# A change to a kernel

A Trainium2 kernel in Tile for eight cores. Each change is traced through the code before it is run; then its result is given, and at the end why.

## The inputs

From the reference program:

~~~python
D_MODEL = 1024
BATCH = 1
SEQ = 1024
DEPTH = 1
GRID_W = 64
CTX_LEN = 256
D_MIX = D_MODEL
ML_HEADS = 4
ML_HEAD_DIM = 128
ML_WIDTH = ML_HEADS * ML_HEAD_DIM
HG_HEADS = 4
HG_HEAD_DIM = 128
HG_WIDTH = HG_HEADS * HG_HEAD_DIM
ML_COLS = 4 * ML_WIDTH + 4 * ML_HEADS
HG_COLS = 5 * HG_WIDTH
IN_COLS = ML_COLS + HG_COLS
CONV_W = 3
D_FF = 2816
ML_CHUNK = 64
HG_CHUNK = 32
N_MOD = 6
EPS = 1e-6
kernel_name = "hybrid_mlstm_hgrn2_convffn_prefix_block"
F32 = jnp.float32
_drawn_inputs = setup_float32
def setup_float32(seed: int = 0) -> dict:
    key = jax.random.key(0)
    ks = jax.random.split(key, 24)
    nrm = lambda k, shape, s: jax.random.normal(k, shape, F32) * s
    L, D = DEPTH, D_MODEL
    gate_b = jnp.concatenate([
        nrm(ks[8], (L, ML_HEADS), 0.1),
        jnp.linspace(3.0, 6.0, ML_HEADS, dtype=F32)[None] + nrm(ks[9], (L, ML_HEADS), 0.1),
        nrm(ks[10], (L, ML_HEADS), 0.1),
        jnp.linspace(3.0, 6.0, ML_HEADS, dtype=F32)[None] + nrm(ks[11], (L, ML_HEADS), 0.1)], axis=-1)
    return {
        "x": nrm(ks[0], (BATCH, SEQ, D), 1.0),
        "c": nrm(ks[1], (BATCH, D), 1.0),
        "ctx": nrm(ks[2], (BATCH, CTX_LEN, D), 1.0),
        "c_ctx": nrm(ks[3], (D,), 1.0),
        "w_mod": nrm(ks[4], (L, D, N_MOD * D), D ** -0.5),
        "b_mod": nrm(ks[5], (L, N_MOD * D), 0.02),
        "norm1_w": 1.0 + nrm(ks[6], (L, D), 0.05),
        "w_in": nrm(ks[7], (L, D, IN_COLS), D ** -0.5),
        "mlstm_gate_b": gate_b,
        "mlstm_conv_w": nrm(ks[12], (L, CONV_W, CONV_W, 2 * ML_WIDTH), 1.0 / CONV_W),
        "mlstm_norm_w": 1.0 + nrm(ks[13], (L, ML_WIDTH), 0.05),
        "hgrn_lb_logits": nrm(ks[14], (2, L + 1, HG_WIDTH), 0.1),
        "hgrn_norm_w": 1.0 + nrm(ks[15], (L, HG_WIDTH), 0.05),
        "w_out": nrm(ks[16], (L, D_MIX, D), D_MIX ** -0.5),
        "norm2_w": 1.0 + nrm(ks[17], (L, D), 0.05),
        "w_up": nrm(ks[18], (L, D, 2 * D_FF), D ** -0.5),
        "ffn_conv_w": nrm(ks[19], (L, CONV_W, CONV_W, 2 * D_FF), 1.0 / CONV_W),
        "w_down": nrm(ks[20], (L, D_FF, D), D_FF ** -0.5),
        "final_norm_w": 1.0 + nrm(ks[21], (D,), 0.05),
    }
def setup_float32(seed=0):
    import zlib
    import numpy as np
    out = dict(_drawn_inputs(seed))
    spreads = {}
    factors = {'ctx': 3.131,
     'norm1_w': 2.676,
     'mlstm_norm_w': 13.486,
     'hgrn_lb_logits': 8.0,
     'hgrn_norm_w': 3.017,
     'norm2_w': 4.051}
    for name, (base, spread) in spreads.items():
        noise = np.random.default_rng([zlib.crc32(name.encode()), seed]).standard_normal(out[name].shape)
        drawn = base * np.exp(spread * noise) if base else spread * noise
        out[name] = __import__('jax').numpy.asarray(drawn.astype(out[name].dtype))
    for name, factor in factors.items():
        out[name] = (out[name] * factor).astype(out[name].dtype)
    return out
def setup_inputs():
    return {k: jnp.asarray(v).astype(jnp.bfloat16) for k, v in setup_float32(0).items()}
~~~

## The kernel

This version passes the check below. Parts that the changes do not touch are left out, as marked.

~~~python
import math
from concourse import mybir
import concourse.bass as bass
from concourse.kernels.custom_comms.operand import DstId, remote_transfer
from concourse.libnrt import PhysicalAddress, get_dma_mask_from_physical, logical_to_physical_core_id
BF = mybir.dt.bfloat16
F32 = mybir.dt.float32
U8 = mybir.dt.uint8
AF = mybir.ActivationFunctionType
ALU = mybir.AluOpType
AX = mybir.AxisListType
G = [list(range(8))]
EPS = 1e-6
LNS = math.log(128.0 ** -0.5)
SC = 128.0 ** -0.5
def input_shard_spec():
    return {}
def kernel(tc, ins, outs):
    nc = tc.nc
    pid = nc.partition_id()
    head = pid % 4
    typ = pid // 4
    def a2a(dst, src, pat):
        with tc.collective(replica_groups=G, shared_outs=[dst], sems=1) as cc:
            inc = cc.remote_dma_broadcast_einops(dst, src, remote_sem=cc.sems[0], rearrange=pat)
            cc.wait_inc(cc.sems[0], inc, acquire=[dst])
    def ag(dst, src, pat):
        with tc.collective(replica_groups=G, shared_outs=[dst], sems=1) as cc:
            inc = cc.remote_dma_broadcast_einops(dst, src, remote_sem=cc.sems[0], repeat=pat)
            cc.wait_inc(cc.sems[0], inc, acquire=[dst])
    def multi(pairs, kind, pat):
        with tc.collective(replica_groups=G, shared_outs=[d for d, _ in pairs], sems=len(pairs)) as cc:
            incs = [cc.remote_dma_broadcast_einops(d, s_, remote_sem=cc.sems[i], **{kind: pat}) for i, (d, s_) in enumerate(pairs)]
            for i, (d, _) in enumerate(pairs):
                cc.wait_inc(cc.sems[i], incs[i], acquire=[d])
# ... lines 36 to 48 left out
    def after(later, first):
        tc.add_manual_dep(later.ins, first.ins.name, mybir.DependencyInfo(mybir.DependencyClass.Sync, mybir.DependencyReason.DATA), reason="load order")
    mm = nc.tensor.matmul
    act = nc.scalar.activation
    V = nc.vector
    P = nc.gpsimd
    PE, ACT, DVE, POOL = mybir.EngineType.PE, mybir.EngineType.Activation, mybir.EngineType.DVE, mybir.EngineType.Pool
    LNEXP, SILU, EXP = "natural_log_exp_and_others", "silu_and_others", "exp_and_others"
    def table(name):
        nc.scalar.preload_act_table_set(name)
# ... lines 59 to 64 left out
    with es:
# ... lines 66 to 68 left out
        def ps(shape, dt=F32):
            return psp.tile(shape, dt, tag="ps", name="ps")
        def sb(shape, dt, name, tag=None):
            return pool.tile(shape, dt, name=name, tag=tag or name)
        def asel(out, in_, pattern, base, cm, op=ALU.is_ge, fill=0.0):
            P.affine_select(out=out, in_=in_, pattern=pattern, base=base, channel_multiplier=cm, compare_op=op, fill=fill)
# ... lines 75 to 107 left out
        HT = sb([128, 2, 8, 512], BF, "HT")
# ... lines 109 to 124 left out
        with tc.manual_schedule(engines={PE, ACT, DVE}):
# ... lines 126 to 158 left out
            for q in range(4):
                for i in range(2):
                    dt = 2 * q + i
                    o_ = snd[:, q // 2, 256 * (q % 2) + 128 * i:256 * (q % 2) + 128 * i + 128]
                    if q % 2 == 0:
                        act(out=o_, in_=pst[q][:, i, :], func=AF.Identity, scale=am[:, dt, 0:1], bias=mod1[:, dt, 0:1])
                    else:
                        V.tensor_scalar(out=o_, in0=pst[q][:, i, :], scalar1=am[:, dt, 0:1], scalar2=mod1[:, dt, 0:1], op0=ALU.mult, op1=ALU.add)
# ... lines 167 to 169 left out
        after(nc.sync.dma_start(out=wA[:, :, 0:128], in_=w_in[:, :, bass.ds(offA, 128)]), imod)
        after(nc.sync.dma_start(out=wA[:, :, 128:144], in_=w_in[:, :, 2048:2064]), imod)
# ... lines 172 to 201 left out
        mod2 = modg2[:].rearrange("p r j -> p (r j)")
        def mod2_mv():
            psm2 = ps([128, 4])
            for j in range(4):
                for k in range(8):
                    mm(psm2[:, j:j + 1], wmod2[:, k, j * 128:(j + 1) * 128], sc[:, 0, k:k + 1], start=(k == 0), stop=(k == 7))
            V.tensor_tensor(out=modl2[:], in0=psm2[:], in1=cols[:, 16:20], op=ALU.add)
        xT = sb([128, 8, 128], BF, "xT", tag="snd")
        def pre_tr(copy):
            pxt = ps([128, 8, 128], BF)
            for dt in range(8):
                nc.tensor.transpose(pxt[:, dt, :], xa[:, 128 * dt:128 * dt + 128], idb[:])
            copy(out=xT[:], in_=pxt[:])
            pf = ps([128, 2, 3, 10], BF)
            for ab in range(2):
                for j in range(3):
                    n_ = 128 if j < 2 else 96
                    nc.tensor.transpose(pf[0:n_, ab, j, 0:9], frow[:, ab, 128 * j:128 * j + n_], idb[0:9, 0:9])
            copy(out=fcw[:, :, 0:2], in_=pf[:, :, 0:2, 0:9])
            copy(out=fcw[0:96, :, 2], in_=pf[0:96, :, 2, 0:9])
# ... lines 222 to 227 left out
        def lat(p, h, i):
            return HT[:, p, 4 * h:4 * h + 4, 128 * i:128 * i + 128]
        def proj_ctx(w, evac):
            pc = ps([128, 8, 32])
            for k in range(8):
                mm(pc[:], w(k), HTc[:, k], start=(k == 0), stop=(k == 7))
            evac(pc[:].rearrange("p a b -> p (a b)"), -1)
        def proj_half(w, h, evac):
            pl = ps([128, 4, 128])
            for k in range(8):
                mm(pl[:], w(k), lat(k // 4, h, k % 4), start=(k == 0), stop=(k == 7))
            evac(pl[:].rearrange("p a b -> p (a b)"), h)
        def proj(w, with_ctx, evac):
            pl = [ps([128, 4, 128]) for _ in range(2)]
            for p in range(2):
                for h in range(2):
                    for i in range(4):
                        k = 4 * p + i
                        mm(pl[h][:], w(k), lat(p, h, i), start=(k == 0), stop=(k == 7))
            for h in range(2):
                evac(pl[h][:].rearrange("p a b -> p (a b)"), h)
            if with_ctx:
                proj_ctx(w, evac)
        def tokproj(w, c, n):
            pv = ps([128, n])
            for k in range(8):
                if c < 2:
                    lh = HTc[:, k, 4 * c:4 * c + 4, :].rearrange("p a b -> p (a b)")
                else:
                    lh = HT[:, k // 4, c - 2, 128 * (k % 4):128 * (k % 4) + 128]
                mm(pv[:], lh, w[:, k, 0:n], start=(k == 0), stop=(k == 7))
            return pv
        def seg(h):
            return slice(0, 256) if h < 0 else slice(256 + 512 * h, 768 + 512 * h)
        def finish(hs, gw, scale, lnsc):
            n = len(hs)
            l0 = hs[0][0]
            hss = pool.tile([128, n], F32, name="hss", bufs=3)
            jk = pool.tile([128, 128], BF, name="jk", bufs=2)
            mx = pool.tile([128, n, 128], BF, name="mx", bufs=3)
            for i, (_, h_) in enumerate(hs):
                act(out=jk[:], in_=h_, func=AF.Square, scale=scale, accum_out=hss[:, i:i + 1])
            act(out=hss[:], in_=hss[:], func=AF.Ln, scale=1.0 / 128, bias=epst[:])
            if lnsc is None:
                act(out=hss[:], in_=hss[:], func=AF.Exp, scale=-0.5)
            else:
                act(out=hss[:], in_=hss[:], func=AF.Exp, scale=-0.5, bias=lnsc)
            for i, (l, h_) in enumerate(hs):
                V.scalar_tensor_tensor(out=mx[:, i, :], in0=h_, scalar=hss[:, i:i + 1], in1=gw[:, l, :], op0=ALU.mult, op1=ALU.mult)
            def transpose():
                pt = ps([128, n, 128], BF)
                for i in range(n):
                    nc.tensor.transpose(pt[:, i, :], mx[:, i, :], idb[:])
                V.tensor_copy(out=sout[:, l0:l0 + n, :], in_=pt[:])
            return transpose
        def border(t, rows_, cols_):
            P.memset(t[:, 0:1, :], 0.0)
            P.memset(t[:, rows_ - 1:rows_, :], 0.0)
            P.memset(t[:, :, 0:1], 0.0)
            P.memset(t[:, :, cols_ - 1:cols_], 0.0)
        def mlstm():
# ... lines 289 to 309 left out
            PT = (3, 4, 5, 7, 2)
            dg = sb([128, 2, 5, 128], BF, "dg")
            table(LNEXP)
            gt = sb([128, 10, 16], F32, "gt")
            def evv(pv, c):
                V.tensor_tensor(out=gt[:, c, :], in0=pv[:, 128:144], in1=gb[:], op=ALU.add)
                act(out=vall[:, c, 0:128], in_=pv[:, 0:128], func=AF.Copy)
            pvs = [ps([128, 144]) for _ in range(6)]
            for p in range(2):
# ... lines 319 to 333 left out
            for t_, o_ in ((fg, 4), (ig, 0)):
                V.tensor_copy(out=t_[:, 0, :].unsqueeze(2), in_=gt[:, :, bass.ds(o_ + head, 1)])
                V.tensor_copy(out=t_[:, 1, 1::-1].unsqueeze(2), in_=gt[:, 0:2, bass.ds(8 + o_ + head, 1)])
                V.tensor_copy(out=t_[:, 1, 9:1:-1].unsqueeze(2), in_=gt[:, 2:10, bass.ds(8 + o_ + head, 1)])
            def evpad(pad):
                def f(p, h):
                    if h < 0:
                        act(out=cpad[:, 1:257], in_=p, func=AF.Copy)
                    else:
                        act(out=pad[:, 1 + 8 * h:9 + 8 * h, 1:65], in_=p.rearrange("p (a b) -> p a b", b=64), func=AF.Copy)
                return f
            qT = sb([128, 1024], BF, "qT")
            kT = sb([128, 1280], BF, "kT")
            ac = [sb([128, 16, 64], F32, f"ac{i}") for i in range(2)]
            pad2 = (kpad, qpad)
            w9 = lambda i, t: cwc[:, i, t:t + 1]
            vw = lambda i, t: pad2[i][:, t // 3:t // 3 + 16, t % 3:t % 3 + 64]
            def cbegin(i, ts):
                P.tensor_scalar(out=ac[i][:], in0=vw(i, 0), scalar1=w9(i, 0), scalar2=0.0, op0=ALU.mult, op1=ALU.add)
                for t in ts:
                    b_ = base.tile([128, 16, 64], F32, name="acb", tag="wmod1") if t == 2 else sb([128, 16, 64], F32, "acb2")
                    act(out=b_[:], in_=vw(i, t), func=AF.Copy, scale=w9(i, t))
                    P.tensor_tensor(out=ac[i][:], in0=ac[i][:], in1=b_[:], op=ALU.add)
            def ctaps(i, ts):
                for t in ts:
                    if i == 0 and t == 0:
                        V.tensor_scalar(out=ac[i][:], in0=vw(i, t), scalar1=w9(i, t), scalar2=None, op0=ALU.mult)
                        continue
                    V.scalar_tensor_tensor(out=ac[i][:], in0=vw(i, t), scalar=w9(i, t), in1=ac[i][:], op0=ALU.mult, op1=ALU.add)
            pcx = {}
            def conv(i, h):
                if h < 0:
                    pck = ps([128, 256])
                    for t in range(3):
                        mm(pck[:], dg[:, 0, t, :], cpad[:, t:t + 256], start=(t == 0), stop=(t == 2))
                    pcx[0, -1] = pck
                    return
                pcv = ps([128, 8, 64])
                for ti, t in enumerate(PT[0:5 - i]):
                    dy, dx = t // 3, t % 3
                    mm(pcv[:], dg[:, i, ti, :], pad2[i][:, 8 * h + dy:8 * h + dy + 8, dx:dx + 64], start=(ti == 0), stop=(ti == 4 - i))
                pcx[i, h] = pcv
            def ctotal(i, h):
                a_ = ac[i][:, 8 * h:8 * h + 8]
                V.tensor_tensor(out=a_, in0=pcx[i, h][:], in1=a_, op=ALU.add)
                o = kT[:, 256 + 512 * h:768 + 512 * h] if i == 0 else qT[:, 512 * h:512 * h + 512]
                act(out=o, in_=a_.rearrange("p a b -> p (a b)"), func=AF.Silu)
            def col(d, l):
                return l + 2 if d == 0 else 9 - l
            nf = sb([128, 2, 10], F32, "nf")
            V.tensor_scalar(out=nf[:], in0=fg[:], scalar1=-1.0, scalar2=0.0, op0=ALU.mult, op1=ALU.max)
            af = sb([128, 2, 10], F32, "af")
            V.scalar_tensor_tensor(out=af[:], in0=fg[:], scalar=-1.0, in1=fg[:], op0=ALU.mult, op1=ALU.min)
            act(out=af[:], in_=af[:], func=AF.Exp)
            act(out=af[:], in_=af[:], func=AF.Ln, bias=1.0)
            wk, wq = (lambda k: wB[:, k, 0:128]), (lambda k: wB[:, k, 128:256])
            proj_half(wk, 0, evpad(kpad))
            lf = sb([128, 2, 10], F32, "lf")
# ... lines 392 to 431 left out
            M = sb([10, 2, 128], F32, "M")
            V.tensor_tensor(out=M[:], in0=ml[:], in1=ex[:].unsqueeze(2).to_broadcast([10, 2, 128]), op=ALU.max)
            ME = sb([128, 2, 11], F32, "ME")
            V.tensor_copy(out=ME[:].rearrange("p a b -> p (a b)"), in_=pe[:, 0:22])
            ws = sb([128, 2, 10], F32, "ws")
            V.tensor_sub(out=ws[:], in0=gc[:], in1=ME[:, :, 1:11])
            act(out=ws[:], in_=ws[:], func=AF.Exp)
            dec = sb([128, 2, 10], F32, "dec")
            V.tensor_sub(out=dec[:], in0=ME[:, :, 0:10], in1=ME[:, :, 1:11])
            act(out=dec[:], in_=dec[:], func=AF.Exp)
            MEs = sb([128, 2, 10], F32, "MEs")
            V.tensor_scalar(out=MEs[:], in0=ME[:, :, 0:10], scalar1=LNS, scalar2=None, op0=ALU.add)
            gs = sb([128, 2, 10], F32, "gs")
            V.tensor_scalar(out=gs[:], in0=gc[:], scalar1=LNS, scalar2=None, op0=ALU.add)
            GM = sb([128, 2, 8, 128], F32, "GM")
            for h in range(2):
                for d in range(2):
                    c0 = col(d, 4 * h)
                    cs_ = slice(c0, c0 + 4) if d == 0 else slice(c0, c0 - 4, -1)
                    P.tensor_tensor(out=GM[:, d, 4 * h:4 * h + 4], in0=mneg[:, d:d + 1, :].to_broadcast([128, 4, 128]), in1=gs[:, d, cs_].unsqueeze(2).to_broadcast([128, 4, 128]), op=ALU.subtract)
            pm = ps([128, 2, 10])
            for d in range(2):
# ... lines 454 to 458 left out
            V.tensor_tensor(out=emm[:], in0=pm[:], in1=bc[:], op=ALU.add)
            act(out=emm[:], in_=emm[:], func=AF.Exp, scale=-1.0)
            table(SILU)
            act(out=kT[:, 0:256], in_=pcx[0, -1][:], func=AF.Silu)
# ... lines 463 to 470 left out
            W = sb([128, 2, 8, 128], BF, "W")
            tho = sb([128, 8, 128], F32, "tho")
            def oproj(h):
                pv = ps([128, 4, 128])
                for i in range(4):
                    for k in range(8):
                        mm(pv[:, i, :], HT[:, k // 4, 4 * h + i, 128 * (k % 4):128 * (k % 4) + 128], wA[:, k, 144:272], start=(k == 0), stop=(k == 7))
                return lambda: act(out=tho[:, 4 * h:4 * h + 4, :], in_=pv[:], func=AF.Tanh, scale=0.5)
            def mask(d, h):
                h4 = slice(4 * h, 4 * h + 4)
                pM = ps([128, 4, 128])
                for i in range(4):
                    c_ = col(d, 4 * h + i)
                    mm(pM[:, i, :], Mt[:, d, c_:c_ + 1].to_broadcast([128, 128]), idf[:], start=True, stop=True)
                V.tensor_tensor(out=GM[:, d, h4], in0=pM[:], in1=GM[:, d, h4], op=ALU.add)
                act(out=W[:, d, h4, :], in_=GM[:, d, h4], func=AF.Exp, scale=-1.0)
                for i in range(4):
                    c_ = col(d, 4 * h + i)
                    act(out=wi[:, d, 4 * h + i, :], in_=pM[:, i, :], func=AF.Exp, scale=-1.0, bias=MEs[:, d, c_:c_ + 1])
            kw = sb([128, 2, 10, 128], BF, "kw")
            pk = [ps([128, 8, 128], BF), ps([128, 2, 128], BF)]
            for c in range(2):
                nc.tensor.transpose(pk[1][:, c, :], kT[:, 128 * c:128 * c + 128], idb[:])
            for l in range(8):
                nc.tensor.transpose(pk[0][:, l, :], kT[:, 256 + 128 * l:384 + 128 * l], idb[:])
            V.tensor_tensor(out=kw[:, 0, 0:2, :], in0=pk[1][:], in1=ws[:, 0, 0:2].unsqueeze(2).to_broadcast([128, 2, 128]), op=ALU.mult)
            V.tensor_tensor(out=kw[:, 1, 1::-1, :], in0=pk[1][:], in1=ws[:, 1, 1::-1].unsqueeze(2).to_broadcast([128, 2, 128]), op=ALU.mult)
            V.tensor_tensor(out=kw[:, 0, 2:9, :], in0=pk[0][:, 0:7], in1=ws[:, 0, 2:9].unsqueeze(2).to_broadcast([128, 7, 128]), op=ALU.mult)
            V.tensor_tensor(out=kw[:, 1, 8:1:-1, :], in0=pk[0][:, 1:8], in1=ws[:, 1, 8:1:-1].unsqueeze(2).to_broadcast([128, 7, 128]), op=ALU.mult)
            Cf = sb([128, 2, 2, 129], F32, "Cf")
            Cb = sb([128, 2, 9, 129], BF, "Cb")
            qi = sb([128, 2, 1024], BF, "qi")
            Pm = sb([128, 2, 8, 128], BF, "Pm")
            def state(c):
                pu = ps([128, 2, 129])
                for d in range(2):
                    n_ = c if d == 0 else (1 - c if c < 2 else 11 - c)
                    mm(pu[:, d, :], kw[:, d, c, :], vall[:, n_, :], start=True, stop=True)
                for d in range(2):
                    if c == 0:
                        V.tensor_copy(out=Cf[:, d, 0, :], in_=pu[:, d, :])
                    else:
                        V.scalar_tensor_tensor(out=Cf[:, d, c % 2, :], in0=Cf[:, d, (c + 1) % 2, :], scalar=dec[:, d, c:c + 1], in1=pu[:, d, :], op0=ALU.mult, op1=ALU.add)
                if c >= 1:
                    P.tensor_copy(out=Cb[:, :, c, :], in_=Cf[:, :, c % 2, :])
# ... lines 516 to 534 left out
            for h in range(2):
                pS = ps([128, 4, 128])
                pS2.append(pS)
                for i in range(4):
                    l = 4 * h + i
# ... lines 540 to 549 left out
            P.tensor_scalar(out=tho[:], in0=tho[:], scalar1=1.0, scalar2=1.0, op0=ALU.add, op1=ALU.mult)
            P.tensor_tensor(out=gw[:], in0=tho[:], in1=nwh[:].unsqueeze(1).to_broadcast([128, 8, 128]), op=ALU.mult)
            for d in range(2):
                V.tensor_tensor(out=qi[:, d, :], in0=qT[:], in1=wi[:, d].rearrange("p a b -> p (a b)"), op=ALU.mult)
# ... lines 554 to 557 left out
            den = sb([128, 2, 8], F32, "den")
            mod2_mv()
            pre_tr(lambda out, in_: act(out=out, in_=in_, func=AF.Copy))
            groups = ((0, 1, 2), (3, 4, 5), (6, 7))
            pOs, hss, mxs = [], [], []
            def s_out(g):
                ls = groups[g]
                n_ = len(ls)
                p_ = []
                for d in range(2):
                    pO = ps([128, 3, 129])
                    p_.append(pO)
                    for i, l in enumerate(ls):
                        mm(pO[:, i, :], Pm[:, d, l, :], vall[:, l + 2, :], start=True, stop=False)
                        mm(pO[:, i, :], qi[:, d, 128 * l:128 * l + 128], Cb[:, d, col(d, l) - 1, :], start=False, stop=True)
                pOs.append(p_)
                for d in range(2):
                    c0 = col(d, ls[0])
                    em = emm[:, d, c0:c0 + n_] if d == 0 else emm[:, d, c0:c0 - n_:-1]
                    V.scalar_tensor_tensor(out=den[:, d, ls[0]:ls[0] + n_], in0=p_[d][:, 0:n_, 128], scalar=-1.0, in1=em, op0=ALU.mult, op1=ALU.max)
                for d in range(2):
                    dn = den[:, d, ls[0]:ls[0] + n_]
                    V.tensor_tensor(out=dn, in0=dn, in1=p_[d][:, 0:n_, 128], op=ALU.max)
                V.reciprocal(out=den[:, :, ls[0]:ls[0] + n_], in_=den[:, :, ls[0]:ls[0] + n_])
            def s_first(g):
                for i, l in enumerate(groups[g]):
                    act(out=hsum[:, l, :], in_=pOs[g][0][:, i, 0:128], func=AF.Copy, scale=den[:, 0, l:l + 1])
            def s_second(g):
                for i, l in enumerate(groups[g]):
                    V.scalar_tensor_tensor(out=hsum[:, l, :], in0=pOs[g][1][:, i, 0:128], scalar=den[:, 1, l:l + 1], in1=hsum[:, l, :], op0=ALU.mult, op1=ALU.add)
            def s_sq(g):
                hs_ = sb([128, 3], F32, f"hss{g}")
                hss.append(hs_)
                for i, l in enumerate(groups[g]):
                    jk = pool.tile([128, 128], BF, name="jk", bufs=2)
                    act(out=jk[:], in_=hsum[:, l, :], func=AF.Square, accum_out=hs_[:, i:i + 1])
            def s_rs(g):
                hs_ = hss[g][:, 0:len(groups[g])]
                act(out=hs_, in_=hs_, func=AF.Ln, scale=1.0 / 128, bias=epst[:])
                act(out=hs_, in_=hs_, func=AF.Exp, scale=-0.5)
            def s_mix(g):
                mx = sb([128, 3, 128], BF, f"mx{g}")
                mxs.append(mx)
                for i, l in enumerate(groups[g]):
                    V.scalar_tensor_tensor(out=mx[:, i, :], in0=hsum[:, l, :], scalar=hss[g][:, i:i + 1], in1=gw[:, l, :], op0=ALU.mult, op1=ALU.mult)
            def s_tr(g):
                ls = groups[g]
                pt = ps([128, 3, 128], BF)
                for i in range(len(ls)):
                    nc.tensor.transpose(pt[:, i, :], mxs[g][:, i, :], idb[:])
                V.tensor_copy(out=sout[:, ls[0]:ls[0] + len(ls), :], in_=pt[:, 0:len(ls)])
# ... lines 609 to 629 left out
        def hgrn():
            olb = sb([128, 2], F32, "olb")
            nolb = sb([128, 2, 2], F32, "nolb")
            cl = cols[:, 20:24].rearrange("p (d e) -> p d e", e=2)
            V.tensor_tensor(out=olb[:].unsqueeze(2), in0=cl[:, :, 1:2], in1=cl[:, :, 0:1], op=ALU.subtract)
            act(out=olb[:], in_=olb[:], func=AF.Tanh, scale=0.5)
            V.tensor_scalar(out=olb[:], in0=olb[:], scalar1=0.25, scalar2=0.25, op0=ALU.mult, op1=ALU.add)
            V.tensor_scalar(out=olb[:], in0=olb[:], scalar1=0.5 - 2.0 ** -25, scalar2=None, op0=ALU.min)
# ... lines 638 to 664 left out
            def masks_b():
                V.tensor_copy(out=m8[:, 0], in_=mb[:])
                pmt = ps([128, 3, 128])
                for i in range(3):
                    nc.tensor.transpose(pmt[:, i, :], mb[:, i, :], idf[:])
                V.tensor_copy(out=m8[:, 1], in_=pmt[:])
            SH = []
            for d in range(2):
                t_ = sb([128, 8, 128], BF, f"SH{d}")
                V.memset(t_[:], 0.0)
                SH.append(t_)
            hq = sb([128, 1024], BF, "hq")
            th, kh, e1, e1i, eP, eQ, t8 = [], [], [], [], [], [], []
            def zproj(d):
                t_ = sb([128, 1280], F32, f"th{d}")
                th.append(t_)
                def evz(p, h):
                    act(out=t_[:, seg(h)], in_=p, func=AF.Tanh, scale=0.5)
                proj(lambda k: wA[:, k, 144 * d:144 * d + 128], True, evz)
            cs8, d1s = [], []
            def keep(d):
                kh.append(sb([128, 1280], BF, f"kh{d}"))
                k1, k0 = (nolb[:, 0, 0:1], olb[:, 0:1]) if d == 0 else (ob2[:, 1:2], ob2[:, 0:1])
                P.tensor_scalar(out=kh[d][:], in0=th[d][:], scalar1=k1, scalar2=k0, op0=ALU.mult, op1=ALU.add)
            def prep_ln(d):
                lfh = sb([128, 1280], F32, f"lfh{d}")
                cs = sb([128, 160, 8], F32, f"cs{d}")
                csf = cs[:].rearrange("p a b -> p (a b)")
                rm = (rmask if d == 0 else rmb)[:].rearrange("p a b -> p (a b)")
                f1, f0 = (olb[:, 0:1], nolb[:, 1, 0:1]) if d == 0 else (ob2[:, 0:1], ob2[:, 2:3])
                act(out=lfh[:], in_=th[d][:], func=AF.Ln, scale=f1, bias=f0)
                if d == 0:
                    V.tensor_tensor_scan(out=csf, data0=rm, data1=lfh[:], initial=0.0, op0=ALU.mult, op1=ALU.add)
                else:
                    V.tensor_tensor_scan(out=csf[:, ::-1], data0=rm[:, ::-1], data1=lfh[:, ::-1], initial=0.0, op0=ALU.mult, op1=ALU.add)
                cs8.append(cs)
            def center(d):
                cs = cs8[d]
                mid = 3 if d == 0 else 4
                d1 = sb([128, 160, 8], F32, f"d1{d}", tag=f"lfh{d}")
                d1s.append(d1)
                P.tensor_tensor(out=d1[:], in0=cs[:], in1=cs[:, :, mid:mid + 1].to_broadcast([128, 160, 8]), op=ALU.subtract)
            eC, tE = [], []
            sqe = sb([128, 1024], F32, "sq")
            def prep_exp(d):
                cs = cs8[d]
                end = 7 if d == 0 else 0
                d1 = d1s[d]
                d1f = d1[:].rearrange("p a b -> p (a b)")
                e1.append(sb([128, 1024], BF, f"e1{d}"))
                e1i.append(sb([128, 1280], BF, f"e1i{d}"))
                t8.append(sb([128, 160], F32, f"t8{d}"))
                eC.append(sb([128, 1024], BF, f"eP{d}"))
                tE.append(sb([128, 160], F32, f"tE{d}"))
                act(out=e1i[d][:], in_=d1f, func=AF.Exp, scale=-1.0)
                act(out=tE[d][:].unsqueeze(2), in_=d1[:, :, end:end + 1], func=AF.Exp)
                if d == 0:
                    act(out=sqe[:], in_=sqe[:], func=AF.Ln, bias=1.0)
                    act(out=sqe[:], in_=sqe[:], func=AF.Exp, scale=-1.0)
                act(out=e1[d][:], in_=d1f[:, 256:1280], func=AF.Exp)
                act(out=eC[d][:], in_=cs[:, 32:160].rearrange("p a b -> p (a b)"), func=AF.Exp)
                act(out=t8[d][:].unsqueeze(2), in_=cs[:, :, end:end + 1], func=AF.Exp)
            b8 = lambda t: t.rearrange("p (a b) -> p a b", b=8)
            def prod_k(d):
                eQ.append(sb([128, 1280], BF, f"eQ{d}"))
                V.tensor_tensor(out=e1i[d][:], in0=kh[d][:], in1=e1i[d][:], op=ALU.mult)
                P.tensor_tensor(out=b8(eQ[d][:]), in0=b8(e1i[d][:]), in1=tE[d][:].unsqueeze(2).to_broadcast([128, 160, 8]), op=ALU.mult)
            def prod_q(d):
                V.tensor_tensor(out=e1[d][:], in0=hq[:], in1=e1[d][:], op=ALU.mult)
                V.tensor_tensor(out=eC[d][:], in0=hq[:], in1=eC[d][:], op=ALU.mult)
                eP.append(eC[d])
            def scores(k_ap, q_ap, sel_fn):
                out = []
                for h in range(2):
                    pS = ps([128, 4, 128])
                    for i in range(4):
                        l = 4 * h + i
                        mm(pS[:, i, :], k_ap[:, 128 * l:128 * l + 128], q_ap[:, 128 * l:128 * l + 128], start=True, stop=True)
                    out.append(lambda pS=pS, h=h: sel_fn(pS, h))
                return out
            def run(fs):
                for f in fs:
                    f()
            def cpred(d, mi):
                def f(pS, h):
                    V.copy_predicated(out=SH[d][:, 4 * h:4 * h + 4, :], mask=m8[:, d, mi, :].unsqueeze(1).to_broadcast([128, 4, 128]), data=pS[:])
                return f
            def crect(d, L):
                def f(pS, h):
                    for b in range(128 // (2 * L)):
                        s0 = 2 * L * b + (L if d else 0)
                        t0 = 2 * L * b + (0 if d else L)
                        act(out=SH[d][s0:s0 + L, 4 * h:4 * h + 4, t0:t0 + L], in_=pS[s0:s0 + L, :, t0:t0 + L], func=AF.Copy)
                return f
            late = []
            def level(d, L):
                qP, kQ = eP[d], eQ[d]
                if L == 8:
                    f = cpred(d, 1)
                elif L == 16 and d == 1:
                    f = cpred(d, 2)
                else:
                    f = crect(d, L)
                sel = scores(kQ[:, 256:1280], qP[:], f)
                qv = qP[:].rearrange("p (b h l) -> p b h l", h=2, l=L)
                kv = kQ[:].rearrange("p (b h l) -> p b h l", h=2, l=L)
                tv = t8[d][:].rearrange("p (b h) -> p b h", h=2)
                nb = 1280 // (2 * L)
                nl = 1024 // (2 * L)
                hi, lo = (1, 0) if d == 0 else (0, 1)
                def wide_q():
                    (P if L == 64 else V).tensor_tensor(out=qv[:, :, hi, :], in0=qv[:, :, hi, :], in1=tv[:, nb - nl:nb, lo:lo + 1].to_broadcast([128, nl, L]), op=ALU.mult)
                if L < 64:
                    wide_q()
                else:
                    late.append(wide_q)
                (V if L == 64 and d == 1 else P).tensor_tensor(out=kv[:, :, lo, :], in0=kv[:, :, lo, :], in1=tv[:, :, hi:hi + 1].to_broadcast([128, nb, L]), op=ALU.mult)
                tn = sb([128, nb], F32, f"t{2 * L}_{d}")
                V.tensor_tensor(out=tn[:].unsqueeze(2), in0=tv[:, :, 0:1], in1=tv[:, :, 1:2], op=ALU.mult)
                t8[d] = tn
                return sel
            def sigmoid_rows(e, x_ap):
                act(out=e, in_=x_ap, func=AF.Exp, scale=-1.0)
                act(out=e, in_=e, func=AF.Ln, bias=1.0)
                act(out=e, in_=e, func=AF.Exp, scale=-1.0)
            hqp = []
            def evq(p, h):
                hqp.append((p, h))
            vgr = sb([128, 10, 256], BF, "vgr")
            vall = vgr[:, :, 0:128]
            def vg(cs_):
                for c in cs_:
                    pv = tokproj(wB, c, 256 if c >= 2 else 128)
                    act(out=vgr[:, c, 0:256 if c >= 2 else 128], in_=pv[:], func=AF.Copy)
            zproj(0)
            table(LNEXP)
            keep(0)
            prep_ln(0)
            t_ = sb([128, 1280], F32, "th1")
            th.append(t_)
            def evz(p, h):
                sigmoid_rows(t_[:, seg(h)], p)
            proj(lambda k: wA[:, k, 144:272], True, evz)
            center(0)
            masks_b()
            proj(lambda k: wH[:, k, :], False, evq)
            prep_ln(1)
            keep(1)
            for p, h in hqp:
                act(out=sqe[:, 512 * h:512 * h + 512], in_=p, func=AF.Exp, scale=-1.0)
            center(1)
            prep_exp(0)
            prod_k(0)
            for p, h in hqp:
                V.tensor_tensor(out=hq[:, 512 * h:512 * h + 512], in0=p, in1=sqe[:, 512 * h:512 * h + 512], op=ALU.mult)
            prod_q(0)
            vg((0, 1, 2, 3, 4, 5))
            prep_exp(1)
            vg((6,))
            b0 = scores(e1i[0][:, 256:1280], e1[0][:], cpred(0, 0))
            b0[0]()
            prod_k(1)
            b0[1]()
            prod_q(1)
            vg((7,))
            l08 = level(0, 8)
            vg((8,))
            b1 = scores(e1i[1][:, 256:1280], e1[1][:], cpred(1, 0))
            run(l08)
            l18 = level(1, 8)
            l016 = level(0, 16)
            run(b1)
            vg((9,))
            run(l18)
            l116 = level(1, 16)
            run(l016)
            gw = sb([128, 8, 128], F32, "gw")
            gn = sb([128, 8, 128], F32, "cs0")
            sigmoid_rows(gw[:], vgr[:, 2:10, 128:256])
            l032 = level(0, 32)
            run(l116)
            run(l032)
            l132 = level(1, 32)
            run(l132)
            kqs = []
            Sf = sb([128, 2, 2, 128], F32, "Sf")
            Sb = sb([128, 2, 9, 128], BF, "Sb")
            def keys(d):
                t_ = sb([128, 10, 128], BF, f"kqs{d}")
                kqs.append(t_)
                pk = [ps([128, 8, 128], BF), ps([128, 2, 128], BF)]
                for c in range(2):
                    nc.tensor.transpose(pk[1][:, c, :], eQ[d][:, 128 * c:128 * c + 128], idb[:])
                for l in range(d, 7 + d):
                    nc.tensor.transpose(pk[0][:, l, :], eQ[d][:, 256 + 128 * l:384 + 128 * l], idb[:])
                a, b = ((0, 4), (4, 7)) if d == 0 else ((4, 8), (1, 4))
                if d == 0:
                    act(out=t_[:, 0:2, :], in_=pk[1][:], func=AF.Copy)
                    act(out=t_[:, 2 + a[0]:2 + a[1], :], in_=pk[0][:, a[0]:a[1], :], func=AF.Copy)
                else:
                    V.tensor_copy(out=t_[:, 0:2, :], in_=pk[1][:])
                    V.tensor_copy(out=t_[:, 2 + a[0]:2 + a[1], :], in_=pk[0][:, a[0]:a[1], :])
                act(out=t_[:, 2 + b[0]:2 + b[1], :], in_=pk[0][:, b[0]:b[1], :], func=AF.Copy)
            l064 = level(0, 64)
            l164 = level(1, 64)
            run(l064)
            run(l164)
            keys(0)
            keys(1)
            for f in late:
                f()
            P.tensor_tensor(out=gn[:], in0=vgr[:, 2:10, 128:256], in1=nw[:, 1:2, :].to_broadcast([128, 8, 128]), op=ALU.mult)
            P.tensor_tensor(out=gw[:], in0=gw[:], in1=gn[:], op=ALU.mult)
            mod2_mv()
            pre_tr(lambda out, in_: act(out=out, in_=in_, func=AF.Copy))
            def state_mm(cs_):
                pu = ps([128, 2, 2, 128])
                for i, c in enumerate(cs_):
                    for d in range(2):
                        n_ = c if d == 0 else (1 - c if c < 2 else 11 - c)
                        mm(pu[:, i, d, :], kqs[d][:, n_, :], vall[:, n_, :], start=True, stop=True)
                return [pu[:, i] for i in range(len(cs_))]
            def state(c, pu):
                for d in range(2):
                    n_ = c if d == 0 else (1 - c if c < 2 else 11 - c)
                    if c == 0:
                        V.tensor_copy(out=Sf[:, d, 0, :], in_=pu[:, d, :])
                    else:
                        V.scalar_tensor_tensor(out=Sf[:, d, c % 2, :], in0=Sf[:, d, (c + 1) % 2, :], scalar=t8[d][:, n_:n_ + 1], in1=pu[:, d, :], op0=ALU.mult, op1=ALU.add)
                if c >= 1:
                    act(out=Sb[:, :, c, :], in_=Sf[:, :, c % 2, :], func=AF.Copy)
            pOs, hss, mxs = {}, {}, {}
            def s_out(g):
                pO = ps([128, 2, 128])
                pOs[g] = pO
                for i, l in enumerate((g, 7 - g)):
                    mm(pO[:, i, :], SH[0][:, l, :], vall[:, l + 2, :], start=True, stop=False)
                    mm(pO[:, i, :], SH[1][:, l, :], vall[:, l + 2, :], start=False, stop=False)
                    mm(pO[:, i, :], eP[0][:, 128 * l:128 * l + 128], Sb[:, 0, l + 1, :], start=False, stop=False)
                    mm(pO[:, i, :], eP[1][:, 128 * l:128 * l + 128], Sb[:, 1, 8 - l, :], start=False, stop=True)
            def s_sq(g):
                hs_ = sb([128, 2], F32, f"hss{g}")
                hss[g] = hs_
                for i in range(2):
                    jk = pool.tile([128, 128], BF, name="jk", bufs=2)
                    act(out=jk[:], in_=pOs[g][:, i, :], func=AF.Square, scale=SC, accum_out=hs_[:, i:i + 1])
                act(out=hs_[:], in_=hs_[:], func=AF.Ln, scale=1.0 / 128, bias=epst[:])
                act(out=hs_[:], in_=hs_[:], func=AF.Exp, scale=-0.5, bias=lnsc[:])
            mx = sb([128, 8, 128], BF, "mx")
            ptr = ps([128, 8, 128], BF)
            def s_mix(g):
                for i, l in enumerate((g, 7 - g)):
                    V.scalar_tensor_tensor(out=mx[:, l, :], in0=pOs[g][:, i, :], scalar=hss[g][:, i:i + 1], in1=gw[:, l, :], op0=ALU.mult, op1=ALU.mult)
            def s_tr(g):
                for l in (g, 7 - g):
                    nc.tensor.transpose(ptr[:, l, :], mx[:, l, :], idb[:])
            pus = []
            for c in range(0, 9, 2):
                pus += state_mm(range(c, min(c + 2, 9)))
            for c in range(6):
                state(c, pus[c])
            s_out(3)
            state(6, pus[6])
            s_sq(3)
            s_out(2)
            state(7, pus[7])
            s_sq(2)
            s_out(1)
            state(8, pus[8])
            s_mix(3)
            s_out(0)
            s_sq(1)
            s_mix(2)
            s_tr(3)
            s_tr(2)
            s_sq(0)
            s_mix(1)
            V.tensor_copy(out=sout[:, 2:6, :], in_=ptr[:, 2:6, :])
            s_tr(1)
            s_mix(0)
            act(out=sout[:, 1, :], in_=ptr[:, 1, :], func=AF.Copy)
            act(out=sout[:, 6, :], in_=ptr[:, 6, :], func=AF.Copy)
            s_tr(0)
            act(out=sout[:, 0, :], in_=ptr[:, 0, :], func=AF.Copy)
            V.tensor_copy(out=sout[:, 7, :], in_=ptr[:, 7, :])
        with tc.If(pid < 4) as cmp:
            with tc.sbuf_pool(name="ml", bufs=1) as pool, tc.manual_schedule(engines={PE, ACT, DVE, POOL}):
                mlstm()
        with cmp.Else():
            with tc.sbuf_pool(name="hg", bufs=1) as pool, tc.manual_schedule(engines={PE, ACT, DVE, POOL}):
                hgrn()
        with tc.manual_schedule(engines={PE, ACT, DVE, POOL}):
            rin = base.tile([128, 8, 128], BF, name="rin", tag="junk")
# ... lines 958 to 962 left out
            a2m = base.tile([128, 8], F32, name="a2m")
            V.scalar_tensor_tensor(out=a2m[:], in0=mod2[:, 16:24], scalar=1.0, in1=cols[:, 8:16], op0=ALU.add, op1=ALU.mult)
            grow = base.tile([128, 1024], F32, name="grow", tag="gm")
# ... lines 966 to 968 left out
            GROW = ((1, 24),)
            def rows_g2():
              for gi, b0 in GROW:
                for q in range(2):
                    pgm = ps([128, 4, 128])
                    for i in range(4):
                        dt = b0 + q * 4 + i
                        mm(pgm[:, i, :], mod2[:, dt:dt + 1].to_broadcast([128, 128]), idf[:], start=True, stop=True)
                    V.tensor_copy(out=grow[:, 512 * q:512 * q + 512], in_=pgm[:].rearrange("p a b -> p (a b)"))
            POT = {(j, ab): (0, 2) if j + ab else () for j in range(3) for ab in range(2)}
            DVT = {k: (6, 8, 1) if v else (0, 2, 6, 8, 1) for k, v in POT.items()}
            PET = [[3, 4, 5, 7]] * 3
            def diag(j):
                n_ = 128 if j < 2 else 96
                out = []
                for ab in range(2):
                    for t in PET[j]:
                        out.append(P.tensor_scalar(out=fd[0:n_, ab, j, t, 0:n_], in0=idb[0:n_, 0:n_], scalar1=fcw[0:n_, ab, j, t:t + 1], scalar2=0.0, op0=ALU.mult, op1=ALU.add))
                return out
            pads = []
            for i in range(2):
                p_ = sb([128, 2, 18, 66], BF, f"fpad{i}")
                for ab in range(2):
                    border(p_[:, ab], 18, 66)
                pads.append(p_)
            diag(0)
            junk = base.tile([128, 1024], BF, name="junkf", tag="junk")
            x1 = base.tile([128, 1024], F32, name="x1", tag="wB")
            x1T = base.tile([128, 8, 128], F32, name="x1T", tag="HTr")
            sq = base.tile([128, 8, 128], BF, name="sq", tag="HTc")
            hn = base.tile([128, 8, 128], F32, name="hn", tag="wmod1")
            h2 = sb([128, 4, 256], BF, "h2")
            H2 = base.tile([128, 4, 8, 256], BF, name="H2", tag="HT")
            prs = ps([128, 128])
            def rsum(q):
                for dt in (2 * q, 2 * q + 1):
                    mm(prs[:], onesb[:], sq[:, dt, :], start=(dt == 0), stop=(dt == 7))
# ... lines 1006 to 1018 left out
            r2 = sb([128, 128], F32, "r2")
            act(out=r2[:], in_=prs[:], func=AF.Ln, scale=1.0 / 1024, bias=epst[:])
            act(out=r2[:], in_=r2[:], func=AF.Exp, scale=-0.5)
            for q in range(4):
                d2 = slice(2 * q, 2 * q + 2)
                V.tensor_tensor(out=hn[:, d2, :], in0=x1T[:, d2, :], in1=r2[:].unsqueeze(1).to_broadcast([128, 2, 128]), op=ALU.mult)
                for i in range(2):
                    dt = 2 * q + i
                    o_ = h2[:, q, 128 * i:128 * i + 128]
                    if i < 1:
                        act(out=o_, in_=hn[:, dt, :], func=AF.Identity, scale=a2m[:, dt:dt + 1], bias=mod2[:, 8 + dt:9 + dt])
                    else:
                        V.tensor_scalar(out=o_, in0=hn[:, dt, :], scalar1=a2m[:, dt:dt + 1], scalar2=mod2[:, 8 + dt:9 + dt], op0=ALU.mult, op1=ALU.add)
# ... lines 1032 to 1041 left out
        U = sb([128, 3, 8, 128], BF, "U")
# ... lines 1043 to 1045 left out
        def upmm(j, ab, ps2, q):
            n_ = 128 if j < 2 else 96
            for h in range(2):
                for i in range(2):
                    k = 2 * q + i
                    ffirst.append(mm(ps2[h][0:n_], wup[:, k, ab, 128 * j:128 * j + n_], H2[:, q, 4 * h:4 * h + 4, 128 * i:128 * i + 128], start=(k == 0), stop=(k == 7)))
        def upev(j, ab, ps2):
            n_ = 128 if j < 2 else 96
            for h in range(2):
                act(out=pads[j % 2][0:n_, ab, 1 + 8 * h:9 + 8 * h, 1:65], in_=ps2[h][0:n_].rearrange("p a (r c) -> p (a r) c", c=64), func=AF.Copy)
        def up(j, ab):
            ps2 = [ps([128, 4, 128]) for _ in range(2)]
            for q in range(4):
                upmm(j, ab, ps2, q)
            upev(j, ab, ps2)
        def view(j, ab, t):
            n_ = 128 if j < 2 else 96
            return pads[j % 2][0:n_, ab, t // 3:t // 3 + 16, t % 3:t % 3 + 64]
        def begin(j, ab):
            n_ = 128 if j < 2 else 96
            a_ = pool.tile([128, 16, 64], F32, name=f"acc{ab}", bufs=2)
            accs[j, ab] = a_
            w = lambda t: fcw[0:n_, ab, j, t:t + 1]
            for i, t in enumerate(POT[j, ab]):
                if i == 0:
                    P.tensor_scalar(out=a_[0:n_], in0=view(j, ab, t), scalar1=w(t), scalar2=0.0, op0=ALU.mult, op1=ALU.add)
                else:
                    b_ = base.tile([128, 16, 64], F32, name="accb", tag=("wA", "HTc")[ab])
                    act(out=b_[0:n_], in_=view(j, ab, t), func=AF.Copy, scale=w(t))
                    P.tensor_tensor(out=a_[0:n_], in0=a_[0:n_], in1=b_[0:n_], op=ALU.add)
        def taps(j, ab):
            n_ = 128 if j < 2 else 96
            a_ = accs[j, ab]
            w = lambda t: fcw[0:n_, ab, j, t:t + 1]
            for t in DVT[j, ab]:
                if not POT[j, ab] and t == 0:
                    V.tensor_scalar(out=a_[0:n_], in0=view(j, ab, t), scalar1=w(t), scalar2=None, op0=ALU.mult)
                    continue
                V.scalar_tensor_tensor(out=a_[0:n_], in0=view(j, ab, t), scalar=w(t), in1=a_[0:n_], op0=ALU.mult, op1=ALU.add)
        def conv(j, ab):
            n_ = 128 if j < 2 else 96
            pad = pads[j % 2]
            pcs[j, ab] = []
            for h in range(2):
                pcv = ps([128, 8, 64])
                pcs[j, ab].append(pcv)
                for i, t in enumerate(PET[j]):
                    dy, dx = t // 3, t % 3
                    mm(pcv[0:n_], fd[0:n_, ab, j, t, 0:n_], pad[0:n_, ab, 8 * h + dy:8 * h + dy + 8, dx:dx + 64], start=(i == 0), stop=(i == len(PET[j]) - 1))
        def total(j, ab, now=True):
            n_ = 128 if j < 2 else 96
            a_ = accs[j, ab]
            s_ = pool.tile([128, 16, 64], BF, name=f"sum{ab}", bufs=2)
            sums[j, ab] = s_
            for h in range(2):
                h8 = slice(8 * h, 8 * h + 8)
                V.tensor_tensor(out=(a_ if ab == 0 else s_)[0:n_, h8], in0=pcs[j, ab][h][0:n_], in1=a_[0:n_, h8], op=ALU.add)
            if ab == 0 and now:
                silu(j)
        def silu(j):
            n_ = 128 if j < 2 else 96
            for h8 in (slice(0, 8), slice(8, 16)):
                act(out=sums[j, 0][0:n_, h8], in_=accs[j, 0][0:n_, h8], func=AF.Silu)
        def gate(j):
            n_ = 128 if j < 2 else 96
            V.tensor_tensor(out=u[0:n_, j].rearrange("p a b -> p (a b)"), in0=sums[j, 0][0:n_].rearrange("p a b -> p (a b)"), in1=sums[j, 1][0:n_].rearrange("p a b -> p (a b)"), op=ALU.mult)
        def send(j):
            a2a(U[:, j], u[:, j], "R p S t -> S p R t")
        wdn = sb([128, 3, 8, 1024], BF, "wdn")
        wd = ins["w_down"][0].rearrange("(r k) c -> k r c", k=352)
        fnw = base.tile([128, 1024], BF, name="fnw", tag="snd")
        y = base.tile([128, 1024], F32, name="y", tag="wA")
        yf = base.tile([128, 1024], F32, name="yf", tag="wmod1")
        yo = base.tile([128, 1024], BF, name="yo", tag="wH")
        s3 = sb([128, 8], F32, "s3")
        SEG = ((0, 512), (512, 768), (768, 1024))
        with tc.manual_schedule(engines={PE, ACT, DVE}):
# ... lines 1123 to 1178 left out
            P.tensor_tensor(out=s3[:, 5:6], in0=s3[:, 4:5], in1=mhalf[:, 0:1], op=ALU.pow)
            act(out=yo[:, 0:384], in_=yf[:, 0:384], func=AF.Copy, scale=s3[:, 5:6])
            V.tensor_scalar(out=yo[:, 384:1024], in0=yf[:, 384:1024], scalar1=s3[:, 5:6], scalar2=None, op0=ALU.mult)
        yg = base.tile([128, 4, 8, 256], BF, name="yg", tag="HT")
# ... lines 1183 to 1187 left out
~~~

## The check

Each version is built for the chip and then run in the instruction-level simulator with its race detector on. The run must end, and the outputs must be finite and agree with the reference within bounds. A version can fail by a data race, a semaphore race, a deadlock, NaN or inf, wrong values, a read of memory that it has not written, or a refusal by the build. The simulator fills memory that was never written with NaN and refuses most reads of bytes that still belong to an earlier tile. Tile gives a tile its slot at its first write; tiles of one tag take their slots in the order in which the code first writes them, while other ready work may be reordered; a deadlock over slots is found when the kernel is built.

## Change 1, to the kernel above

~~~diff
--- before.py
+++ after.py
@@ -706,22 +706,20 @@
                 P.tensor_tensor(out=d1[:], in0=cs[:], in1=cs[:, :, mid:mid + 1].to_broadcast([128, 160, 8]), op=ALU.subtract)
             eC, tE = [], []
             sqe = sb([128, 1024], F32, "sq")
-            def prep_exp(d):
+            def prep_k(d):
+                end = 7 if d == 0 else 0
+                e1i.append(sb([128, 1280], BF, f"e1i{d}"))
+                tE.append(sb([128, 160], F32, f"tE{d}"))
+                act(out=e1i[d][:], in_=d1s[d][:].rearrange("p a b -> p (a b)"), func=AF.Exp, scale=-1.0)
+                act(out=tE[d][:].unsqueeze(2), in_=d1s[d][:, :, end:end + 1], func=AF.Exp)
+            def prep_q(d):
+                e1.append(sb([128, 1024], BF, f"e1{d}"))
+                act(out=e1[d][:], in_=d1s[d][:, 32:160].rearrange("p a b -> p (a b)"), func=AF.Exp)
+            def prep_c(d):
+                end = 7 if d == 0 else 0
                 cs = cs8[d]
-                end = 7 if d == 0 else 0
-                d1 = d1s[d]
-                d1f = d1[:].rearrange("p a b -> p (a b)")
-                e1.append(sb([128, 1024], BF, f"e1{d}"))
-                e1i.append(sb([128, 1280], BF, f"e1i{d}"))
                 t8.append(sb([128, 160], F32, f"t8{d}"))
                 eC.append(sb([128, 1024], BF, f"eP{d}"))
-                tE.append(sb([128, 160], F32, f"tE{d}"))
-                act(out=e1i[d][:], in_=d1f, func=AF.Exp, scale=-1.0)
-                act(out=tE[d][:].unsqueeze(2), in_=d1[:, :, end:end + 1], func=AF.Exp)
-                if d == 0:
-                    act(out=sqe[:], in_=sqe[:], func=AF.Ln, bias=1.0)
-                    act(out=sqe[:], in_=sqe[:], func=AF.Exp, scale=-1.0)
-                act(out=e1[d][:], in_=d1f[:, 256:1280], func=AF.Exp)
                 act(out=eC[d][:], in_=cs[:, 32:160].rearrange("p a b -> p (a b)"), func=AF.Exp)
                 act(out=t8[d][:].unsqueeze(2), in_=cs[:, :, end:end + 1], func=AF.Exp)
             b8 = lambda t: t.rearrange("p (a b) -> p a b", b=8)
@@ -731,6 +729,7 @@
                 P.tensor_tensor(out=b8(eQ[d][:]), in0=b8(e1i[d][:]), in1=tE[d][:].unsqueeze(2).to_broadcast([128, 160, 8]), op=ALU.mult)
             def prod_q(d):
                 V.tensor_tensor(out=e1[d][:], in0=hq[:], in1=e1[d][:], op=ALU.mult)
+            def prod_c(d):
                 V.tensor_tensor(out=eC[d][:], in0=hq[:], in1=eC[d][:], op=ALU.mult)
                 eP.append(eC[d])
             def scores(k_ap, q_ap, sel_fn):
@@ -793,9 +792,13 @@
             vgr = sb([128, 10, 256], BF, "vgr")
             vall = vgr[:, :, 0:128]
             def vg(cs_):
+                run(vg_mm(cs_))
+            def vg_mm(cs_):
+                out = []
                 for c in cs_:
                     pv = tokproj(wB, c, 256 if c >= 2 else 128)
-                    act(out=vgr[:, c, 0:256 if c >= 2 else 128], in_=pv[:], func=AF.Copy)
+                    out.append(lambda pv=pv, c=c: act(out=vgr[:, c, 0:256 if c >= 2 else 128], in_=pv[:], func=AF.Copy))
+                return out
             zproj(0)
             table(LNEXP)
             keep(0)
@@ -813,28 +816,37 @@
             for p, h in hqp:
                 act(out=sqe[:, 512 * h:512 * h + 512], in_=p, func=AF.Exp, scale=-1.0)
             center(1)
-            prep_exp(0)
+            prep_k(0)
             prod_k(0)
+            act(out=sqe[:], in_=sqe[:], func=AF.Ln, bias=1.0)
+            act(out=sqe[:], in_=sqe[:], func=AF.Exp, scale=-1.0)
             for p, h in hqp:
                 V.tensor_tensor(out=hq[:, 512 * h:512 * h + 512], in0=p, in1=sqe[:, 512 * h:512 * h + 512], op=ALU.mult)
+            vgs = vg_mm(range(6))
+            prep_q(0)
             prod_q(0)
-            vg((0, 1, 2, 3, 4, 5))
-            prep_exp(1)
-            vg((6,))
+            prep_k(1)
+            prod_k(1)
+            run(vgs[0:2])
             b0 = scores(e1i[0][:, 256:1280], e1[0][:], cpred(0, 0))
-            b0[0]()
-            prod_k(1)
-            b0[1]()
+            prep_c(0)
+            run(b0)
+            prod_c(0)
+            prep_q(1)
+            prep_c(1)
+            run(vgs[2:6])
+            l08 = level(0, 8)
             prod_q(1)
-            vg((7,))
-            l08 = level(0, 8)
-            vg((8,))
+            prod_c(1)
+            vg((6, 7))
             b1 = scores(e1i[1][:, 256:1280], e1[1][:], cpred(1, 0))
             run(l08)
             l18 = level(1, 8)
+            vg((8,))
             l016 = level(0, 16)
             run(b1)
             vg((9,))
+            pre_tr(lambda out, in_: act(out=out, in_=in_, func=AF.Copy))
             run(l18)
             l116 = level(1, 16)
             run(l016)
@@ -875,8 +887,6 @@
                 f()
             P.tensor_tensor(out=gn[:], in0=vgr[:, 2:10, 128:256], in1=nw[:, 1:2, :].to_broadcast([128, 8, 128]), op=ALU.mult)
             P.tensor_tensor(out=gw[:], in0=gw[:], in1=gn[:], op=ALU.mult)
-            mod2_mv()
-            pre_tr(lambda out, in_: act(out=out, in_=in_, func=AF.Copy))
             def state_mm(cs_):
                 pu = ps([128, 2, 2, 128])
                 for i, c in enumerate(cs_):
@@ -892,7 +902,10 @@
                     else:
                         V.scalar_tensor_tensor(out=Sf[:, d, c % 2, :], in0=Sf[:, d, (c + 1) % 2, :], scalar=t8[d][:, n_:n_ + 1], in1=pu[:, d, :], op0=ALU.mult, op1=ALU.add)
                 if c >= 1:
-                    act(out=Sb[:, :, c, :], in_=Sf[:, :, c % 2, :], func=AF.Copy)
+                    if c < 6:
+                        act(out=Sb[:, :, c, :], in_=Sf[:, :, c % 2, :], func=AF.Copy)
+                    else:
+                        P.tensor_copy(out=Sb[:, :, c, :], in_=Sf[:, :, c % 2, :])
             pOs, hss, mxs = {}, {}, {}
             def s_out(g):
                 pO = ps([128, 2, 128])
@@ -923,6 +936,7 @@
                 pus += state_mm(range(c, min(c + 2, 9)))
             for c in range(6):
                 state(c, pus[c])
+            mod2_mv()
             s_out(3)
             state(6, pus[6])
             s_sq(3)
~~~

### Trace

1. The diff, hunk by hunk.
 - `prep_exp(d)` is split into `prep_k` (e1i, tE), `prep_q` (e1) and `prep_c` (eC, t8). The `sqe` Ln/Exp pair leaves the function.
 - `prod_q` is split into `prod_q` (e1) and `prod_c` (eC, append to eP).
 - `vg` becomes `run(vg_mm(cs_))`. `vg_mm` does the matmuls and returns evacuation lambdas (tag "ps", tile vgr).
 - The main order of `hgrn` is rewritten. Six tokproj tiles are open at once, and `pre_tr` moves up behind `vg((9,))`.
 - `mod2_mv()` and `pre_tr` leave the place after `gw`.
 - The `Sb` cast for c = 6, 7, 8 moves from ACT to `P.tensor_copy`.
 - `mod2_mv()` now follows `state(5)`.

2. Names and list indices. Appends in the new order:
 - `e1i` and `tE` at prep_k(0), then prep_k(1).
 - `eQ` at prod_k(0), then prod_k(1).
 - `e1` at prep_q(0), then prep_q(1).
 - `eC` and `t8` at prep_c(0), then prep_c(1).
 - `eP` at prod_c(0), then prod_c(1).

 Each list receives index 0 before index 1. `d1s[1]` exists because `center(1)` precedes `prep_k(0)`, and `kh[1]` because `keep(1)` precedes that. Both printed calls of `prep_exp` are removed. `run` is defined above `vg`, and `vg_mm` is bound before the first `vg` call. The lambda binds `pv=pv, c=c`, so no late binding occurs.

3. Shapes. `d1s[d][:, 32:160].rearrange("p a b -> p (a b)")` covers 128·8 = 1024 columns starting at 32·8 = 256, the old `d1f[:, 256:1280]`. `prep_k` covers all 1280 columns. `end` is 7 or 0 as before. For c = 0, 1 the lambda copies 128 columns and the tile has n = 128. For c = 2..5 both are 256.

4. Does `hq` still get its sigmoid? ACT writes exp(-p) into `sqe`, runs prep_k(0), then `act(out=sqe[:], in_=sqe[:], func=AF.Ln, bias=1.0)` and the Exp with scale -1. Only after these comes the DVE multiply by `sqe`. `prod_q(0)` and `prod_c(0)` read `hq` later on DVE. The read-after-write edges follow code order, so the values are the same.

5. First read of each new product.
 - b0 reads `e1i[0]` after prod_k(0) multiplied by kh, and `e1[0]` after prod_q(0).
 - `prod_k(1)` reads e1i[1] and tE[1], both from prep_k(1) just above it.
 - `level(0, 8)` reads `eP[0]` (prod_c(0) done), `eQ[0]` and `t8[0]` (prep_c(0) done).
 - b1 reads e1[1] after prod_q(1), which now stands behind level(0,8) but ahead of b1.
 - `level(1, 8)` reads eP[1], eQ[1] and t8[1], all filled by then.

 No list is indexed early and no tile is read before its writer.

6. Slots reused by tag. `d1` shares tag lfh{d} with `lfh`, whose last reader is the scan in prep_ln, ahead of center. `gn` takes tag "cs0". The last read of cs[0] is in prep_c(0), well before gn is written. No new SBUF tile or larger shape appears, so space is unchanged.

7. PSUM slots: can the six open tiles close a cycle? The pool line is left out. The Trainium skill's PSUM page gives eight banks of 2 KiB per partition, and each "ps" tile here is at most 2 KiB.
 - When `vgs = vg_mm(range(6))` starts, two hqp tiles may still be held. Their release is the DVE `hq` multiply, which needs `sqe` (ACT) and sits behind prod_k(0), needing e1i[0] (ACT) and kh[0] (POOL). None of these needs PE work after hqp.
 - Six vgs plus two b0 make eight. The evacuations of vgs[0:2] stand on ACT before prep_c(0), behind prep_k(1), which needs only center(1) on POOL.
 - POOL order is keep(1), center(1), prod_k(0), prod_k(1). prod_k(1) needs DVE, which stands behind prod_q(0), which needs prep_q(0) on ACT.

 Every edge points backward in code order, so there is no cycle even if two tiles must wait.

8. The middle of the sequence.
 - `run(b0)` on DVE precedes prod_c(0), which needs prep_c(0). ACT has that behind vgs[0:2].
 - level(0,8) takes two slots. By then b0 and vgs[2:6] have releases earlier in their queues.
 - Its `wide_q` overwrites qP on DVE after PE reads it.
 - vg((6,7)) opens two, with l08 two: four.
 - b1 takes two, l08 is drained by `cpred` on DVE, and l18 takes two.
 - vg((8,)) takes one, then l016 two: b1 2 + l18 2 + vg8 1 + l016 2 = 7.

 Here is the tight point. The l016 `wide_q` stands on DVE ahead of `run(b1)`, so b1's slots cannot free first. Seven fit eight, and vg8 frees on ACT with no DVE need, leaving six held.

9. `pre_tr` after `vg((9,))`. It takes two slots, with l18 2 and l016 2 held and b1 drained on DVE. The ACT copies of `pxt` and `pf` now precede the l016 `crect` copies on ACT. They wait for PE transposes of `xa` and `frow`, whose loads are left out but do not come from this branch in the printed lines. `xT` takes tag "snd". The previous holder is the send buffer whose exchange produced HT, which the projections have already consumed. Does the next "snd" tile, `fnw`, come sooner? It is created after the branches, so the order is kept. Both outputs of pf read only written rows and columns: `pf[0:96, :, 2, 0:9]`.

10. ACT tables. `table(LNEXP)` is active. Copy is filler in every set, by the Trainium skill's ScalarE page, and the moved Ln and Exp belong to this set.

11. `Sb` on POOL. `P.tensor_copy(out=Sb[:, :, c, :], in_=Sf[:, :, c % 2, :])` has both operands in SBUF, F32 to BF, so the GpSimd ban on PSUM is not touched. Sf is double-buffered by c % 2: state(8) overwrites half 0 after POOL reads it for c = 6, a tracked write-after-read. The partitions of input and output are equal, so no Q7 core reads another's share. POOL's queue ahead holds gn and gw and a late wide_q, none of which depends on states.
 - s_out(2) needs Sb 3 and 6, behind state(6).
 - s_out(1) needs 2 and 7, behind state(7).
 - s_out(0) needs 1 and 8, behind state(8).

12. `mod2_mv` after state(5). PE has issued five pus tiles. `psm2` is the sixth, and s_out(3) the seventh. `ptr` gets a slot only at s_tr(3). The psm2 reader is on DVE behind state(0..5), which need pus, t8 and the earlier ACT copies out of Sf, so three pus tiles free on the way. The printed reader of `mod2` is `a2m`, after the branch. The collective that carries modl2 is in left-out lines, and the value is still written inside the same branch. At s_out(1) the held tiles are pus(6,7), pus(8) and pO3..pO1, five in all.

13. Weighing. No fault follows from the steps. The riskiest new access is the l016 scores with b1 and l18 still held. It closes because vg8 is emptied by `act(out=vgr[:, c, ...], in_=pv[:], func=AF.Copy)` and the peak of seven fits eight banks. What remains is the unseen size of the PSUM pool and the left-out loads. The forecast is that the version passes.

Verdict before the run: it passes the check (chance of passing: 90 in 100).

### Result

The version passed the check.

## Why change 1 passed

A near version was refused by the build:

~~~text
ValueError: I-1574 (InstTensorCopy): ins[0], tensor 'ps_1565', is in PSUM, which the Pool engine (nc.gpsimd) cannot read or write, and the compiler refuses it. Issue this instruction on nc.vector or nc.scalar, or give it a tensor in SBUF
~~~

From that version to this one:

~~~diff
--- before.py
+++ after.py
@@ -847,4 +847,5 @@
             run(b1)
             vg((9,))
+            pre_tr(lambda out, in_: act(out=out, in_=in_, func=AF.Copy))
             run(l18)
             l116 = level(1, 16)
@@ -937,5 +938,4 @@
                 state(c, pus[c])
             mod2_mv()
-            pre_tr(P.tensor_copy)
             s_out(3)
             state(6, pus[6])
~~~

The easiest place to break is the engine that empties `pre_tr`'s PSUM tiles. `copy(out=xT[:], in_=pxt[:])` and the two `fcw` copies read tiles made by `ps(...)`, which TensorE transposes write, so the `copy` passed in must run on an engine that reaches PSUM. Here that is ACT: `pre_tr(lambda out, in_: act(out=out, in_=in_, func=AF.Copy))`.

The near version had `pre_tr(P.tensor_copy)` after `mod2_mv()`. Its build stopped at an `InstTensorCopy` whose `ins[0]`, `'ps_1565'`, "is in PSUM, which the Pool engine (nc.gpsimd) cannot read or write". The tensor is likely `pxt`, the first tile copied, though the message does not name it. Replacing that call by the ACT form behind `vg((9,))` is the whole difference. The rule comes from the message; the PSUM page of the Trainium skill gives the same ban.

The change's other Pool copy, `P.tensor_copy(out=Sb[:, :, c, :], in_=Sf[:, :, c % 2, :])`, is legal because `Sf` and `Sb` come from `sb`, hence SBUF.

The earlier position also holds: with `l18` and `l016` holding two slots each, `pre_tr` adds two, and its ACT copies wait on no later DVE work.

On a chip. No chip run of this version is shown, and a pass in the simulator leaves that open.

The trace in hindsight. Step 9 names "The ACT copies of `pxt` and `pf`", the deciding fact, but never tests the engine against PSUM; step 11 applies the GpSimd ban only to `Sb`. Step 11 is false in "a late wide_q": `level(0, 64)` and `level(1, 64)` each append one, so Pool has two ahead. Step 12 is false in "five in all": by code order `state(7, pus[7])` stands before `s_out(1)`, leaving the tile of `pus[8]` and three `pO` tiles, four. Step 12 also names `a2m` as the printed reader of `mod2`; `rows_g2` and the `h2` evacuations read it too, all after the branch. Step 13 calls the `l016` scores with `b1` and `l18` held a new access, but the old order issued them so as well; only `vg((8,))` between `l18` and `l016` is new there. None of these touches the verdict. Steps 7 and 8 guessed at the size of the PSUM pool, and step 9 rested on left-out loads of `xa` and `frow` and the first "snd" holder. The pass settles these doubts for the checker.

To carry over. When a copy routine that runs on Pool is passed in as an argument or a copy moves to Pool, check at each call that every operand it touches lies in SBUF, since Pool cannot read or write PSUM.
